# A change to a kernel

A Trainium2 kernel in raw Bass. Each change is traced through the code before it is run; then its result is given, and at the end why.

## The inputs

From the reference program:

~~~python
D_MODEL = 1024
BATCH = 1
SEQ = 512
DEPTH = 1
SSM_EXPAND = 2
D_INNER = SSM_EXPAND * D_MODEL
SSM_HEAD_DIM = 64
SSM_HEADS = D_INNER // SSM_HEAD_DIM
SSM_GROUPS = 8
SSM_HPG = SSM_HEADS // SSM_GROUPS
SSM_STATE = 128
SSM_CONV = 4
SSM_CHUNK = 128
SSM_XBC = D_INNER + 2 * SSM_GROUPS * SSM_STATE
ATT_HEAD_DIM = 64
ATT_HEADS = D_MODEL // ATT_HEAD_DIM
ATT_KV_GROUPS = 4
ATT_HPG = ATT_HEADS // ATT_KV_GROUPS
D_ATT = ATT_HEADS * ATT_HEAD_DIM
CMP_LEN = 32
CMP_STRIDE = 16
CMP_HIDDEN = 256
SEL_BLOCK = 64
SEL_TOPK = 16
WINDOW = 512
Q_BLOCK = 128
ROPE_THETA = 500000.0
ROPE_DIM = ATT_HEAD_DIM // 4
MLP_HIDDEN = 4 * D_MODEL
NORM_EPS = 1e-6
NEG = -1e30
BIG = 1e30
SPLIT_SIZES = (D_INNER, SSM_XBC, SSM_HEADS, D_ATT, 6 * ATT_KV_GROUPS * ATT_HEAD_DIM, 3 * ATT_HEADS, 2 * D_MODEL)
SPLIT_POINTS = tuple(int(v) for v in np.cumsum(SPLIT_SIZES)[:-1])
IN_COLS = sum(SPLIT_SIZES)
kernel_name = 'hybrid_ssd_nsa_gated_block'
~~~

The reference program's inputs, by name, type and shape:

~~~text
x: float32 [1, 512, 1024]
positions: int32 [1, 512]
g_norm_mix: float32 [1, 1024]
w_in: float32 [1, 1024, 10832]
conv_w: float32 [1, 4, 4096]
conv_b: float32 [1, 4096]
dt_bias: float32 [1, 32]
a_log: float32 [1, 32]
d_skip: float32 [1, 32]
g_ssm_norm: float32 [1, 2048]
w_ssm_branch: float32 [1, 2048, 1024]
cmp_pe_k: float32 [1, 32, 64]
cmp_pe_v: float32 [1, 32, 64]
w_cmp_k1: float32 [1, 2048, 256]
w_cmp_k2: float32 [1, 256, 64]
w_cmp_v1: float32 [1, 2048, 256]
w_cmp_v2: float32 [1, 256, 64]
w_attn_branch: float32 [1, 1024, 1024]
w_o: float32 [1, 1024, 1024]
g_norm_mlp: float32 [1, 1024]
w_up: float32 [1, 1024, 4096]
w_down: float32 [1, 4096, 1024]
g_norm_final: float32 [1024]
~~~

## The kernel

This version passes the check below. Parts that the changes do not touch are left out, as marked.

~~~python
from contextlib import ExitStack
import numpy as np
import concourse.bass as bass
from concourse import mybir
F32 = mybir.dt.float32
F32R = mybir.dt.float32r
BF16 = mybir.dt.bfloat16
I32 = mybir.dt.int32
ALU = mybir.AluOpType
ACT = mybir.ActivationFunctionType
AX = mybir.AxisListType
P = 128
S = 512
D = 1024
KT = D // P
NC = S // P
D_INNER = 2048
HEADS = 32
GROUPS = 8
HPG = HEADS // GROUPS
# ... lines 21 to 23 left out
HD = 64
# ... lines 25 to 49 left out
K_ID, K_TRI, K_STRI, K_PERM, K_CB, K_CM, K_F = 0, 128, 256, 384, 512, 640, 768
# ... lines 51 to 83 left out
        self.eng, self.sem, self.n, self.base = eng, sem, 0, 0
# ... lines 85 to 90 left out
        self.before, self.per = self.n, per
# ... lines 92 to 95 left out
def build(nc, a, out):
    ctx = ExitStack()
    with ctx:
        sem_names = {}
        def sem(name):
            return ctx.enter_context(nc.semaphore(name))
        at = [16512]
        def sb(name, shape, dt=F32, offset=None):
            size = 4 if dt in (F32, F32R, I32) else 2
            nbytes = (int(np.prod(shape[1:])) * size + 31) // 32 * 32
            where = at[0] if offset is None else offset
            if offset is None:
                at[0] += nbytes
            assert where + nbytes <= 229344, (name, where + nbytes)
            return nc.alloc_sbuf_tensor_at(name, list(shape), dt, offset=where)
        cst = sb("cst", [P, K_N])
        ident = cst[:, K_ID:K_ID + P]
        tri = cst[:, K_TRI:K_TRI + P]
        stri = cst[:, K_STRI:K_STRI + P]
        perm = cst[:, K_PERM:K_PERM + P]
        cmask = cst[:, K_CM:K_CM + 128].rearrange("p (t k) -> p t k", t=NC)
        ones = sb("ones", [P, P])
        mean_ssm = sb("mean_ssm", [P, P])
        ident_bf = sb("ident_bf", [P, P], BF16)
        causal_bf = sb("causal_bf", [P, P], BF16)
        vt = sb("vt", [P, 240])
        eps_col = sb("eps_col", [P, 8])
        stat = sb("stat", [P, 16])
# ... lines 124 to 131 stand in the diff
        wlo = [sb(f"wlo{i}", [P, KT * P], F32R) for i in range(2)]
        h_hi = sb("h_hi", [P, KT, S], F32R)
        h_lo = sb("h_lo", [P, KT, S], F32R)
        o_hi_at = at[0]
        o_hi = sb("o_hi", [P, KT, S], F32R)
        o_lo_at = at[0]
        o_lo = sb("o_lo", [P, KT, S], F32R)
        region = at[0]
# ... lines 140 to 148 left out
        at[0] = region
# ... lines 150 to 153 left out
        vtok = sb("vtok", [P, 2, NC, KVG * HD])
        assert at[0] <= region + 2 * 4 * NC * D
        at[0] = region + 2 * 4 * NC * D + 4 * D + 8 * 4 * S + 3 * 4 * S
        w1c = sb("w1c", [P, 2, 16, CMP_HID], offset=at[0] - 0)
        at[0] += 32768
        w2c_at = at[0]
        w2c = sb("w2c", [P, 2, 2, 2, HD])
        rope_at = at[0]
        ropeC = sb("ropeC", [P, S])
# ... lines 163 to 169 stand in the diff
        at[0] = region + 2 * 4 * NC * D
        kc = sb("kc", [P, 2, P])
        cbias = sb("cbias", [P, NC, 32])
        rtmp = sb("rtmp", [P, S])
        hid_at = at[0]
# ... lines 175 to 177 left out
        assert at[0] <= region + 2 * 4 * NC * D + 4 * D + 8 * 4 * S
        at[0] = hid_at
# ... lines 180 to 186 left out
        at[0] = kcx_at
# ... lines 188 to 190 left out
        at[0] = region + 2 * 4 * NC * D + 4 * D + 8 * 4 * S + 3 * 4 * S
# ... lines 192 to 198 left out
        prob += [sb(f"prob{4 + i}", [P, S], offset=vtmp_at + 4 * S * i) for i in range(2)]
        q_s = sb("q_s", [P, 4, S], offset=o_lo_at)
        pT = [sb("pT0", [P, 4, 2 * S], offset=o_hi_at + 4 * S), sb("pT1", [P, 4, 2 * S], offset=q_at)]
        at[0] = region
        y_hi = sb("y_hi", [P, 2 * KT, S], F32R)
        y_lo = sb("y_lo", [P, 2 * KT, S], F32R)
        after_y = at[0]
        grp = sb("grp", [P, 6, S])
        xdt = sb("xdt", [P, NC, HPG * HD])
        xdd_at = at[0]
# ... lines 209 to 219 stand in the diff
        sq = xdt[:].rearrange("p (j c) n -> p j (c n)", j=2)
        rs = btok[:].rearrange("p c n -> p (c n)")
        at[0] = after_y
        m_hi = sb("m_hi", [P, KT, S], F32R)
        m_lo = sb("m_lo", [P, KT, S], F32R)
        sig = sb("sig", [P, 2, S])
        mt = sb("mt", [P, 2, S])
        mix_end = at[0]
        at[0] = region
# ... lines 229 to 233 left out
        at[0] = after_y
# ... lines 235 to 237 left out
        at[0] = mix_end
        gfin = sb("gfin", [P, D])
        stat2 = sb("stat2", [P, 2, 24])
        V_CW, V_CB, V_GMIX, V_GSSM, V_GMLP, V_PE, V_D = 0, 128, 160, 168, 184, 192, 224
        bank = [ctx.enter_context(nc.psum_tensor(f"bank{i}", [P, 512], F32)) for i in range(8)]
# ... lines 243 to 292 left out
        kvc_ready = sem("kvc_ready")
# ... lines 294 to 313 left out
        pT_dve = sem("pT_dve")
        pv_done = sem("pv_done")
        o_done = sem("o_done")
        vcd_zeroed = sem("vcd_zeroed")
# ... lines 318 to 327 stand in the diff
        conv_ready = sem("conv_ready")
        z_ready = sem("z_ready")
        x_turned = sem("x_turned")
        b_turned = sem("b_turned")
# ... lines 332 to 340 left out
        eo_summed = sem("eo_summed")
# ... lines 342 to 344 left out
        ysq_ready = sem("ysq_ready")
        yms_done = sem("yms_done")
# ... lines 347 to 434 left out
        def wait_sum(eng, n, sums, done):
            if n < NC - 1:
                eng.wait_ge(sum_done, sums + (n + 1))
# ... lines 438 to 441 left out
        def _(sp):
# ... lines 443 to 460 left out
            sp.dma_start(pos_i[:], a["positions"].to_broadcast([P, S])).then_inc(small_loaded, 16)
# ... lines 462 to 477 left out
            for rr in range(2):
                for j in range(4):
# ... lines 480 to 483 left out
                    for e in range(2):
                        head = rr * 2 + ((2 * pp + e) * R + r2)
                        sp.dma_start(dst[:, :, e, :], columns(w_in, 0, head * HD + C_Q, HD)).then_inc(raw_loaded[j % 2], 16)
# ... lines 487 to 498 left out
            def rows(weight, row, half):
                return weight[bass.ds(row, 2 * P), half * 512:(half + 1) * 512].rearrange("(k p) n -> p k n", p=P)
            for j in range(8):
                load(U_WO + j, j % 2, rows(a["w_o"][0], (j % 4) * 2 * P, j // 4))
                if j == 2:
                    sp.wait_ge(unit_done, U_WO)
                    sp.dma_start(x1[:], a["x"][0].rearrange("(c p) n -> p c n", p=P)).then_inc(x1_loaded, 16)
                    sp.dma_start(gfin[:], a["g_norm_final"].rearrange("(a n) -> a n", a=1).to_broadcast([P, D])).then_inc(gfin_loaded, 16)
# ... lines 507 to 525 left out
        def _(pool):
            nc.gpsimd.memset(ones[:], 1.0).then_inc(ones_set, 1)
            nc.gpsimd.memset(mean_ssm[:], GROUPS / D_INNER).then_inc(ones_set, 1)
            nc.gpsimd.memset(eps_col[:], EPS).then_inc(ones_set, 1)
            def low(slot):
                nc.gpsimd.tensor_tensor(wlo[slot][:], raw[slot][:], whi[slot][:].bitcast(F32),
                                        ALU.subtract).then_inc(wlo_ready, 1)
# ... lines 533 to 536 left out
            for n in range(PAIRS):
                rr, i, g, br = pair(n)
                pool.wait_ge(over_sum_ready, n + 1)
                for r2 in range(2):
                    at_step = 2 * n + r2
                    column = 16 * (br + 1) + g * R + 2 * rr + r2
                    rows = prob[at_step % 6][:, 0:width(n)]
                    nc.gpsimd.tensor_scalar(rows, rows, rsum[:, at_step % 8:at_step % 8 + 1], gate[:, i, column:column + 1],
                                            ALU.mult, ALU.mult).then_inc(prob_ready, 1)
# ... lines 546 to 550 left out
        def _(act):
# ... lines 552 to 569 left out
            for k in range(KT):
                act.wait_ge(xn_turned, k + 1)
                nc.scalar.activation(h_hi[:, k, :], h_bank(k)[:], ACT.Copy,
                                     scale=vt[:, V_GMIX + k:V_GMIX + k + 1]).then_inc(hhi_ready, 1)
# ... lines 574 to 582 left out
            nc.scalar.activation(small[:, 2:3], small[:, 1:2], ACT.Exp).then_inc(dt_exp, 1)
            act.wait_ge(dt_neg, 1)
            nc.scalar.activation(dtw[:, 2, :], dtw[:, 1, :], ACT.Exp).then_inc(dt_exp, 1)
# ... lines 586 to 589 left out
            for j in range(12):
# ... lines 591 to 613 left out
                if j == 4:
                    act.wait_ge(dec_summed, 1)
                    nc.scalar.activation(decs[:].rearrange("p a c h -> p (a c h)"), bank[3][:, 0:256],
                                         ACT.Exp).then_inc(dec_ready, 1)
# ... lines 618 to 627 left out
            def high_q(u):
                act.wait_ge(q_ready, u + 1)
                for e in range(2):
                    rows = slice(e * HD, (e + 1) * HD)
                    nc.scalar.activation(q_hl[rows, 2 * u + e, :], vtmp[rows, u % 2, :], ACT.Copy).then_inc(qhi_ready, 1)
            for u in range(8):
# ... lines 634 to 638 left out
                nc.scalar.activation(q_s[:, u % 4, :], bank[u % 2][:], ACT.Copy,
                                     scale=float(HD) ** -0.5).then_inc(q_copied, 1)
# ... lines 641 to 643 left out
            def cmp_exp(c):
                act.wait_ge(cs_centred, c + 1)
                nc.scalar.activation(cp[:, 1], cp[:, 0], ACT.Exp).then_inc(cs_exp, 1)
# ... lines 647 to 668 left out
            def copy_turned(n):
                rr = pair(n)[0]
                if narrow(n):
                    if n % 2:
                        return
                    to = pT[rr][:, 2 * (n % 2):2 * (n % 2) + 2, 0:width(n)]
                else:
                    to = pT[rr][:, 2 * (n % 2), 0:width(n)]
# ... lines 677 to 684 left out
                nc.scalar.activation(to, src, ACT.Copy).then_inc(pT_act, 1)
# ... lines 686 to 711 left out
            def norm_root(g, sums=2):
                act.wait_ge(yms_done, g + 1)
                nc.scalar.activation(rs, bank[sums][:], ACT.Ln, bias=eps_col[:, 0:1]).then_inc(yln_ready, 1)
                act.wait_ge(yln_ready, g + 1)
                nc.scalar.activation(rs, rs, ACT.Exp, scale=-0.5).then_inc(yrs_ready, 1)
# ... lines 717 to 720 left out
            def squares(g):
                for j in range(2):
                    act.wait_ge(y_gated, g * 2 + (j + 1))
                    nc.scalar.activation(sq[:, j, :], yt[:, j, :], ACT.Square).then_inc(ysq_ready, 1)
            def group(g, first):
# ... lines 726 to 729 left out
                def conv_first(j):
                    nc.scalar.activation(grp[:, j, :], bank[j % 2][:], ACT.Identity,
                                         scale=vt[:, bass.ds(tile_of(j) + (V_CW + 3 * 32), 1)],
                                         bias=vt[:, bass.ds(tile_of(j) + V_CB, 1)]).then_inc(conv_begun, 1)
                def conv_silu(j):
                    act.wait_ge(conv_summed, g * 4 + (j + 1))
# ... lines 736 to 743 stand in the diff
                conv_first(0)
                for j in range(1, 4):
                    arrive(j)
                    conv_first(j)
                    seg_exp(j - 1)
                    if first:
# ... lines 750 to 767 left out
                for j in range(2):
                    act.wait_ge(eo_summed, g * 2 + (j + 1))
                    nc.scalar.activation(eo[:, j, :], bank[6 + j][:, P:S], ACT.Exp).then_inc(eo_ready, 1)
# ... lines 771 to 798 left out
            def second_half(i, order, ready, count, src, sem_to):
                def scale(n):
                    c = order[n]
                    act.wait_ge(n2_rstd[i], n + 1)
                    nc.scalar.activation(xn2[:, c, 0:512], src[:, c, 0:512], ACT.Copy,
                                         scale=stat2[:, i, 12 + c:13 + c]).then_inc(sem_to, 1)
                act.wait_ge(n2_pre[i], 1)
                for n, c in enumerate(order):
# ... lines 807 to 809 left out
                    nc.scalar.activation(stat2[:, i, 16 + c:17 + c], stat2[:, i, 8 + c:9 + c], ACT.Sqrt,
                                         scale=1.0 / D, bias=stat2[:, i, 4 + c:5 + c]).then_inc(n2_rms[i], 1)
# ... lines 812 to 824 left out
            for k in range(KT):
                act.wait_ge(xn2_turned, k + 1)
                nc.scalar.activation(h_hi[:, k, :], h2_bank(k)[:], ACT.Copy,
                                     scale=vt[:, V_GMLP + k:V_GMLP + k + 1]).then_inc(h2hi_ready, 1)
                if k == 3:
                    split_wo(7)
            def quarter(q, last):
                def split_mlp(j):
                    split_next(q * 128 + (MLP_LANDED + 16 * (j // 2 + 1)), q * 16 + (U_MLP + j + 1), j % 2)
                for j in range(9):
                    if j < 8:
                        split_mlp(j)
                        nc.scalar.activation(rel[:, j % 2, :], bank[2 + j % 2][:], ACT.Relu).then_inc(relu_ready, 1)
# ... lines 838 to 853 left out
        def _(dve):
# ... lines 855 to 857 left out
            V.tensor_copy(ident_bf[:], ident).then_inc(masks_ready, 1)
            V.tensor_copy(causal_bf[:], cst[:, K_CB:K_CB + P]).then_inc(masks_ready, 1)
            for c in range(NC):
# ... lines 861 to 863 left out
                V.tensor_scalar(xn[:, c, :], x_sb[:, c, :], stat[:, 12 + c:13 + c], None,
                                ALU.mult).then_inc(xn_ready, 1)
# ... lines 866 to 868 left out
            for k in range(KT):
                dve.wait_ge(hhi_ready, k + 1)
                V.scalar_tensor_tensor(h_lo[:, k, :], h_bank(k)[:], vt[:, V_GMIX + k:V_GMIX + k + 1],
                                       h_hi[:, k, :].bitcast(F32), ALU.mult, ALU.subtract).then_inc(hlo_ready, 1)
# ... lines 873 to 895 left out
            V.tensor_scalar(ropeS[:], ropeS[:], cst[:, K_F + 1:K_F + 2], None, ALU.mult).then_inc(rope_ready, 1)
            dve.wait_ge(unit_done, 1)
            V.tensor_scalar(dtw[:, 0, :], bank[0][0:HEADS, :], small[:, 0:1], None, ALU.add).then_inc(unit_read[0], 1)
            dve.wait_ge(unit_read[0], 1)
            V.scalar_tensor_tensor(dtw[:, 1, :], dtw[:, 0, :], -1.0, dtw[:, 0, :],
                                   ALU.mult, ALU.min).then_inc(dt_neg, 1)
            dve.wait_ge(dt_exp, 2)
            V.tensor_scalar(dtw[:, 3, :], dtw[:, 2, :], 1.0, None, ALU.add).then_inc(dt_one, 1)
# ... lines 904 to 918 left out
            V.scalar_tensor_tensor(dtw[:, 1, :], dtw[:, 0, :], 0.0, dtw[:, 7, :], ALU.max, ALU.add).then_inc(dt_ready, 1)
            dve.wait_ge(dt_ready, 1)
            V.tensor_scalar(dtw[:, 4, :], dtw[:, 1, :], small[:, 2:3], -1.0, ALU.mult, ALU.mult).then_inc(dt_ready, 1)
            def blocks(i):
# ... lines 923 to 927 left out
                for jj in range(16):
                    V.tensor_scalar(blk[:, jj, 0:KVG * CMP].rearrange("p (g k) -> p g k", g=KVG),
                                    kcx[:, i, :, 2 * jj:2 * jj + 16 * (CMP - 1) + 1:16],
                                    vt[:, V_PE + 16 * i + jj:V_PE + 16 * i + jj + 1], None,
                                    ALU.add).then_inc(blk_ready, 1)
            for j in range(12):
# ... lines 934 to 945 left out
                elif kind in (2, 4):
# ... lines 947 to 955 left out
                    step(V.tensor_tensor(rtmp[:], bank[6 + pp][:], ropeS[:], ALU.mult))
                    step(V.tensor_tensor(kT[:, b, pp, :], kT[:, b, pp, :], ropeC[:], ALU.mult))
                    step.wait()
                    V.tensor_tensor(kT[:, b, pp, :], kT[:, b, pp, :], rtmp[:], ALU.add).then_inc(k_ready, 1)
                if j == 1:
                    dve.wait_ge(dt_turned, 1)
                    V.tensor_copy(dtT[:].rearrange("p a c h -> p (a c h)"), bank[2][:, 0:256]).then_inc(dtT_ready, 1)
                if j == 2:
                    dve.wait_ge(ag_turned, 1)
                    V.tensor_copy(gate[:].rearrange("p c n -> p (c n)"), bank[4][:, 0:192]).then_inc(gate_ready, 1)
# ... lines 966 to 976 stand in the diff
                    for e in range(2):
# ... lines 978 to 984 stand in the diff
                                  hv.unsqueeze(2).to_broadcast([P, 8, 4, 32])).then_inc(hidr_ready, 1)
                    step(V.tensor_scalar(cbias[:], cmask, -1.0, -NEG, ALU.add, ALU.mult))
            dve.wait_ge(kvc_summed, 2)
            V.memset(vcd[:], 0.0).then_inc(vcd_zeroed, 1)
            dve.wait_ge(vcd_zeroed, 1)
            for m in range(4):
                rows, two = slice(32 * m, 32 * m + 32), m // 2 * 2
                V.tensor_copy(vcd[rows, two:two + 2, m % 2 * HD:(m % 2 + 1) * HD],
                              bank[3][rows, two * HD:(two + 2) * HD].rearrange("p (g d) -> p g d", g=2)).then_inc(kvc_ready, 1)
            step.wait()
            for n, b in enumerate((1, 0)):
                for e in range(2):
                    rows = slice(e * HD, (e + 1) * HD)
                    dve.wait_ge(kkhi_ready, 4 * n + 2 * e + 2)
                    for to in (e, 1 - e):
                        V.tensor_tensor(kk[b][1][to * HD:(to + 1) * HD, e:KVG:2, :], kT[rows, b, :, :],
                                        kk[b][0][rows, e:KVG:2, :].bitcast(F32), ALU.subtract).then_inc(kklo_ready, 1)
            def cos_q(u):
# ... lines 1003 to 1005 left out
                V.scalar_tensor_tensor(vtmp[:, u % 2, :], bank[u % 2][:], float(HD) ** -0.5, ropeC[:],
                                       ALU.mult, ALU.mult).then_inc(q_cos_ready, 1)
            def rope_q(u):
# ... lines 1009 to 1015 left out
                V.tensor_tensor(roped, roped, rtmp[:], ALU.add).then_inc(q_ready, 1)
            def low_q(u):
                for e in range(2):
                    rows = slice(e * HD, (e + 1) * HD)
                    dve.wait_ge(qhi_ready, 2 * u + e + 1)
                    V.tensor_tensor(q_hl[(1 - e) * HD:(2 - e) * HD, 2 * u + e, :], vtmp[rows, u % 2, :],
                                    q_hl[rows, 2 * u + e, :].bitcast(F32), ALU.subtract).then_inc(qlo_ready, 1)
            def cmp_read(rr, pp):
                dve.wait_ge(cs_ready, rr * 2 + (pp + 1))
                for e in range(2):
                    V.tensor_tensor(cs[:, rr, e, :, 2 * pp:2 * pp + 2],
                                    bank[4 + pp][:].rearrange("p (i h e k) -> p i h e k", i=NC, e=2, k=32)[:, :, :, e],
                                    cbias[:].unsqueeze(2).to_broadcast([P, NC, 2, 32]),
                                    ALU.add).then_inc(cs_read, 1)
            def cmp_centre(c):
# ... lines 1031 to 1037 left out
                V.tensor_tensor(cp[:, 0].rearrange("p (e h) k -> p e h k", e=2), cs[:, rr, :, i],
                                cst8[:, 3, :].rearrange("p (e h) -> p e h", e=2).unsqueeze(3).to_broadcast([P, 2, 4, 32]),
                                ALU.subtract).then_inc(cs_centred, 1)
            def cmp_probs(c):
# ... lines 1042 to 1053 left out
                V.tensor_tensor(cp[:, 2], cp[:, 0], cst8[:, 2, :].unsqueeze(2).to_broadcast([P, 8, 32]),
                                ALU.mult).then_inc(cp_ready, 1)
# ... lines 1056 to 1087 left out
            def low_out(a):
# ... lines 1089 to 1091 left out
                V.tensor_tensor(o_lo[where], bank[6 + a % 2][:, 0:P], o_hi[where].bitcast(F32),
                                ALU.subtract).then_inc(olo_ready, 1)
# ... lines 1094 to 1123 left out
            low_out(PAIRS // 2 - 1)
            def normed_y(g):
                dve.wait_ge(y_gated, g * 2 + 2)
                dve.wait_ge(yrs_ready, g + 1)
# ... lines 1128 to 1133 stand in the diff
                    dve.wait_ge(yhi_ready, g * 2 + (j + 1))
                    dve.wait_ge(yn_ready, g * 2 + (j + 1))
# ... lines 1136 to 1142 stand in the diff
                    dve.wait_ge(yo_done, g * 2 + (j + 1))
                    steps(V.tensor_tensor(eo[:, j, :], bank[4 + j][:, P:S], eo[:, j, :], ALU.mult))
                    steps.wait()
                    steps(V.tensor_tensor(yt[:, j, P:S], yt[:, j, P:S], eo[:, j, :], ALU.add))
                    dve.wait_ge(unit_read[j], g + Z_READ)
                    steps.wait()
                    V.tensor_tensor(yt[:, j, :], yt[:, j, :], grp[:, 4 + j, :], ALU.mult).then_inc(y_gated, 1)
# ... lines 1150 to 1162 stand in the diff
                    for back in range(1, CONV):
                        ins = V.scalar_tensor_tensor(
                            grp[:, j, back:S], bank[j % 2][:, 0:S - back],
                            vt[:, bass.ds(tile + (V_CW + (CONV - 1 - back) * 32), 1)],
                            grp[:, j, back:S], ALU.mult, ALU.add)
                        if back < CONV - 1:
                            ins.then_inc(conv_step, 1)
# ... lines 1170 to 1175 stand in the diff
                if not first:
                    gated(g - 1)
# ... lines 1178 to 1185 stand in the diff
                conv(3)
                if not first:
                    low_y(g - 1)
                for n in range(2):
                    dve.wait_ge(x_turned, g * 2 + (n + 1))
                    src = bank[2 + n][:].rearrange("p (c h d) -> p c h d", c=2, h=HPG)
                    V.tensor_tensor(xdt[:, 2 * n:2 * n + 2].rearrange("p c (h d) -> p c h d", h=HPG), src,
                                    dtT[:, 0, 2 * n:2 * n + 2, heads].unsqueeze(3).to_broadcast([P, 2, HPG, HD]),
                                    ALU.mult).then_inc(xdt_ready, 1)
                    w = 2 - n
                    V.tensor_tensor(xdd[:, 2 * n:2 * n + w].rearrange("p c (h d) -> p c h d", h=HPG), src[:, 0:w],
                                    dd[:, 2 * n:2 * n + w, heads].unsqueeze(3).to_broadcast([P, w, HPG, HD]),
                                    ALU.mult).then_inc(xdd_ready, 1)
                dve.wait_ge(cb_done, g + 1)
                V.tensor_tensor(cbm[:], bank[5][:].rearrange("p (c l) -> p c l", c=NC),
                                tri.unsqueeze(1).to_broadcast([P, NC, P]), ALU.mult).then_inc(cbm_ready, 1)
                dve.wait_ge(cbm_ready, g + 1)
                for c in range(NC):
                    dve.wait_ge(dec_exp, g * 4 + (c + 1))
                    V.tensor_tensor(mdec[:, c], mdec[:, c], cbm[:, c, :].unsqueeze(1).to_broadcast([P, HPG, P]),
                                    ALU.mult).then_inc(mdec_ready, 1)
                dve.wait_ge(st_done, g + 1)
                V.tensor_copy(prev[:, 0, :], bank[4][:, 0:256]).then_inc(prev_ready, 1)
                for c in range(1, NC - 1):
# ... lines 1210 to 1214 left out
                    V.tensor_tensor(prev[:, c, :], prev[:, c, :], bank[4 + c // 2][:, (c % 2) * 256:(c % 2) * 256 + 256],
                                    ALU.add).then_inc(prev_ready, 1)
                for j in range(2):
                    dve.wait_ge(yd_done, g * 2 + (j + 1))
                    steps(V.scalar_tensor_tensor(yt[:, j, :], grp[:, j, :], vt[:, bass.ds(g * 2 + (V_D + j), 1)],
                                                 bank[2 + j][:], ALU.mult, ALU.add))
                assert steps.n == (4 if first else 8)
            group(0, first=True)
            with dve.Fori(1, GROUPS) as g:
                group(g, first=False)
            dve.sem_inc(mlo_ready, 2)
            steps.n, steps.base = 0, GROUPS * 8 - 4
            gated(GROUPS - 1)
            normed_y(GROUPS - 1)
            low_y(GROUPS - 1)
            with dve.Fori(0, 4) as m:
                for t in range(2):
                    dve.wait_ge(mix_sig, m * 4 + (2 * t + 2))
                    dve.wait_ge(mlo_ready, m * 2 + (t + 2))
                    for i, done in ((1, 3), (0, 5)):
                        dve.wait_ge(unit_done, m * 10 + (U_MIX + 5 * t + done))
                        V.tensor_tensor(mt[:, i, :], bank[4 * t + 3 - i][:], sig[:, i, :], ALU.mult).then_inc(mix_part, 1)
                    dve.wait_ge(mix_part, m * 4 + (2 * t + 2))
                    V.tensor_tensor(mt[:, 0, :], mt[:, 0, :], mt[:, 1, :], ALU.add).then_inc(mix_sum, 1)
                    where = bass.ds(m * 2 + t, 1)
                    dve.wait_ge(mhi_ready, m * 2 + (t + 1))
                    V.tensor_tensor(m_lo[:, where, :], mt[:, 0:1, :], m_hi[:, where, :].bitcast(F32),
                                    ALU.subtract).then_inc(mlo_ready, 1)
            dve.sem_inc(down_added, 4)
            dve.wait_ge(x1_loaded, 16)
            def before_roots(i):
                dve.wait_ge(n2_sumsq[i], NC)
                V.tensor_scalar(stat2[:, i, 4:8], stat2[:, i, 0:4], 1.0 / D, EPS, ALU.mult, ALU.add).then_inc(n2_pre[i], 1)
# ... lines 1248 to 1252 left out
            def normed(n):
                c = WO_ORDER[n]
                V.tensor_scalar(xn2[:, c, 512:D], x1[:, c, 512:D], one_over(0, n, c), None, ALU.mult).then_inc(xn2_ready, 1)
            for half in range(2):
                for n, c in enumerate(WO_ORDER):
                    cols = slice(half * 512, half * 512 + 512)
                    wait_sum(dve, n, 3 * half, U_WO + 4 * half + 4)
                    V.tensor_tensor(x1[:, c, cols], bank[4 * half + c][:], x1[:, c, cols], ALU.add).then_inc(x1_ready, 1)
# ... lines 1261 to 1265 left out
            for k in range(KT):
                dve.wait_ge(h2hi_ready, k + 1)
                V.scalar_tensor_tensor(h_lo[:, k, :], h2_bank(k)[:], vt[:, V_GMLP + k:V_GMLP + k + 1],
                                       h_hi[:, k, :].bitcast(F32), ALU.mult, ALU.subtract).then_inc(h2lo_ready, 1)
            def final(n):
                c = DOWN_ORDER[n]
                V.scalar_tensor_tensor(xn2[:, c, 512:D], x1[:, c, 512:D], one_over(1, n, c), gfin[:, 512:D],
                                       ALU.mult, ALU.mult).then_inc(out_ready, 1)
            def quarter(q, last):
                for j in range(9):
                    if j < 8:
# ... lines 1277 to 1279 left out
                        V.tensor_tensor(uf[:, j % 2, :], rel[:, j % 2, :], rel[:, j % 2, :], ALU.mult).then_inc(uf_ready, 1)
                    if j:
                        dve.wait_ge(uhi_ready, q * 8 + j)
                        V.tensor_tensor(u_lo[:, j - 1, :], uf[:, (j - 1) % 2, :], u_hi[:, j - 1, :].bitcast(F32),
                                        ALU.subtract).then_inc(ulo_ready, 1)
                for half in range(2):
                    cols = slice(half * 512, half * 512 + 512)
                    for n, c in enumerate(DOWN_ORDER):
                        wait_sum(dve, n, q * 6 + (6 + 3 * half), q * 16 + (U_MLP + 8 + 4 * half + 4))
                        V.tensor_tensor(x1[:, c, cols], bank[4 * (1 - half) + c][:], x1[:, c, cols],
                                        ALU.add).then_inc(down_added, 1)
                        if last and half and n:
                            final(n - 1)
                    if last and half == 0:
                        before_roots(1)
                        dve.wait_ge(gfin_loaded, 16)
                        for n, c in enumerate(DOWN_ORDER):
                            dve.wait_ge(down_added, 4 + 3 * 2 * NC + (n + 1))
                            V.tensor_tensor(xn2[:, c, 0:512], x1[:, c, 0:512], gfin[:, 0:512],
                                            ALU.mult).then_inc(xg_ready, 1)
# ... lines 1300 to 1304 left out
        def _(pe):
            T = nc.tensor
# ... lines 1307 to 1341 left out
            def swap(src, bank_to, signal):
                T.matmul(bank_to[:], perm, src, start=True, stop=True).then_inc(signal, 1)
# ... lines 1344 to 1370 left out
            for j in range(12):
# ... lines 1372 to 1382 left out
                if j == 2:
                    pe.wait_ge(unit_read[1], 1)
                    for c in range(NC):
                        mm = T.transpose(bank[4][:, c * 48:(c + 1) * 48], ag[:, c * P:(c + 1) * P],
                                         ident[0:48, 0:48])
# ... lines 1388 to 1390 left out
                    dta = dtT[:, 1].rearrange("p c h -> p (c h)")
                    T.matmul(bank[3][:, 0:P], stri, dta, start=True, stop=True)
                    T.matmul(bank[3][:, P:2 * P], ones[:], dta, start=True, stop=True).then_inc(dec_summed, 1)
                if j in (5, 9):
# ... lines 1395 to 1400 stand in the diff
                    pe.wait_ge(hid_ready, 1)
                    for half in range(2):
                        mm = T.matmul(bank[2][:, 0:P], w2c[:, 0, half].rearrange("p e d -> p (e d)"),
                                      hid[:, 0, half].rearrange("p g k -> p (g k)"), start=(half == 0), stop=(half == 1))
                    mm.then_inc(kvc_summed, 1)
                if j == 11:
                    pe.wait_ge(hidr_ready, 1)
                    for g in range(KVG):
                        for half in range(2):
                            mm = T.matmul(bank[3][:, g * HD:(g + 2) * HD], hidr[:, half, g].rearrange("p e k -> p (e k)"),
# ... lines 1411 to 1467 left out
            def turn_cmp(c):
                pe.wait_ge(cp_ready, c + 1)
                to = turn_to(cmp_no[c])
# ... lines 1471 to 1474 left out
            def turn(n):
                i = pair(n)[1]
                for r2 in range(2):
                    pe.wait_ge(prob_ready, 2 * n + r2 + 1)
                    if r2 == 0 or not narrow(n):
                        to = turn_to(turn_no[n][r2])
# ... lines 1481 to 1486 left out
            def weigh(n):
# ... lines 1488 to 1501 left out
                if br:
                    c = 4 * rr + i
                    pe.wait_ge(*copied[cmp_no[c]])
                    pe.wait_ge(kvc_ready, 6)
# ... lines 1506 to 1508 left out
            pe.wait_ge(kvc_ready, 6)
# ... lines 1510 to 1531 left out
            def from_state(g):
                pe.wait_ge(prev_ready, g * 3 + 3)
                for j in range(2):
                    for c in range(1, NC):
                        mm = T.matmul(bank[4 + j][:, c * P:(c + 1) * P], prev[:, c - 1, j * P:(j + 1) * P],
# ... lines 1537 to 1546 stand in the diff
                        pe.wait_ge(unit_read[j], g + Z_READ - 1)
                    else:
# ... lines 1549 to 1565 stand in the diff
                    from_state(g - 1)
                for j in range(1, 4):
                    group_unit(j)
                    seg(j)
                    if j == 2 and not first:
                        norm_sum(g - 1)
                group_unit(4)
                if not first:
# ... lines 1574 to 1594 left out
                for c in range(NC - 1):
                    mm = T.matmul(bank[4 + c // 2][:, (c % 2) * 256:(c % 2) * 256 + 256], btok[:, c, :], xdd[:, c, :],
                                  start=True, stop=True)
                mm.then_inc(st_done, 1)
                pe.wait_ge(mdec_ready, g * 4 + 4)
                for j in range(2):
                    for c in range(NC):
                        for e in range(2):
                            h = 2 * j + e
# ... lines 1604 to 1614 stand in the diff
            def product(u, slot, to, hi, lo, k0, start, stop, landing=None):
                pe.wait_ge(whi_ready, u + 1)
                for k in range(KT):
                    if landing is not None:
                        pe.wait_ge(landing, k + 1)
                    for n, part in enumerate((hi, lo)):
                        T.matmul(to[:], whi[slot][:, k * P:(k + 1) * P], part[:, k0 + k, :],
                                 start=(start and k == 0 and n == 0), stop=False)
                pe.wait_ge(wlo_ready, u + 1)
                for k in range(KT):
# ... lines 1625 to 1654 left out
            def mix(m, first):
                for t in range(2):
                    pe.wait_ge(mlo_ready, m * 2 + (t + 1))
                    for i, (hi, lo, k0, start, stop) in enumerate((
# ... lines 1659 to 1661 left out
                        if first and j in (3, 4):
                            pe.wait_ge(ylo_ready, GROUPS if j == 3 else 2 * GROUPS)
# ... lines 1664 to 1666 left out
                        if first and j == 1:
                            pe.wait_ge(eo_ready, 2 * GROUPS)
                            norm_sum(GROUPS - 1, sums=6)
            pe.wait_ge(unit_read[0], U_Q // 2 + GROUPS)
            pe.wait_ge(unit_read[1], U_Q // 2 + GROUPS)
# ... lines 1672 to 1674 left out
            for j in range(8):
                half, kb = divmod(j, 4)
                if kb == 3 and half == 0:
                    pe.wait_ge(mlo_ready, KT + 2)
                elif kb == 0 and half == 0:
                    pe.wait_ge(mlo_ready, KT + 1)
# ... lines 1681 to 1726 left out
~~~

## The check

Each version is built for the chip and then run in the instruction-level simulator with its race detector on. The run must end, and the outputs must be finite and agree with the reference within bounds. A version can fail by a data race, a semaphore race, a deadlock, NaN or inf, wrong values, a read of memory that it has not written, or a refusal by the build. The simulator fills memory that was never written with NaN and refuses most reads of bytes that still belong to an earlier tile. The race detector takes semaphore waits and drains, with what follows from them, as order. Queue order serves between TensorE's matmuls and transposes, except in the row-tile case below; on another engine it does not order a compute instruction's write after an earlier compute instruction's read, whatever the distance. It also counts as data races, when nothing orders them, two engines on one PSUM bank and 32-partition quadrant, reads included; two matmuls from different row tiles of one tiling mode into one bank and quadrant; and two Pool instructions in which different Q7 cores both read or both write the same 16 partitions, the cores being counted from each operand's start partition. A wait on an engine's compute instruction covers its earlier compute instructions. Most reads of SBUF or PSUM bytes last written under another tensor's name are refused, padding included.

## Change 1, to the kernel above

~~~diff
--- before.py
+++ after.py
@@ -124,8 +124,8 @@
         gate = sb("gate", [P, NC, 48])
         dtT = sb("dtT", [P, 2, NC, HEADS])
         decs = sb("decs", [P, 2, NC, HEADS])
-        dta_parts = sb("dta_parts", [P, 2, NC, HEADS], F32R)
-        stri_r = sb("stri_r", [P, P], F32R)
+        decay_rows = sb("decay_rows", [P, S], F32R)
+        pick = sb("pick", [P, HEADS])
         dd = sb("dd", [P, NC, HEADS])
         raw = [sb(f"raw{i}", [P, KT * P]) for i in range(2)]
         whi = [sb(f"whi{i}", [P, KT * P], F32R) for i in range(2)]
@@ -163,7 +163,10 @@
         ropeS = sb("ropeS", [P, S])
         pos_at = at[0]
         pos_i = sb("pos_i", [P, S], I32)
+        rt_at = at[0]
         rt = sb("rt", [P, 3, S])
+        dta_wide = sb("dta_wide", [P, NC, P], offset=rt_at)
+        decay_hi = sb("decay_hi", [P, S], F32R, offset=rt_at + 4 * S)
         vtmp_at = at[0]
         vtmp = sb("vtmp", [P, 2, S])
         cmp_end = at[0]
@@ -209,11 +212,10 @@
         xdd = sb("xdd", [P, NC - 1, HPG * HD])
         btok = sb("btok", [P, NC, N_STATE])
         cbm = sb("cbm", [P, NC, P])
-        seg_hi = sb("seg_hi", [P, HPG, P], F32R)
-        seg_lo = sb("seg_lo", [P, HPG, P], F32R)
+        picked = [sb(f"picked{i}", [P, HPG, P], F32R) for i in range(2)]
         mdec = sb("mdec", [P, NC, HPG, P])
         prev = sb("prev", [P, NC - 1, HPG * HD])
-        dtab = sb("dtab", [P, NC - 1, HPG * HD])
+        pick_wide = sb("pick_wide", [P, HPG, HD], F32R)
         yt = sb("yt", [P, 2, S])
         eo = sb("eo", [P, 2, (NC - 1) * P], offset=xdd_at)
         ssm_end = at[0]
@@ -318,10 +320,15 @@
         ohi_ready = sem("ohi_ready")
         olo_ready = sem("olo_ready")
         segr_ready = sem("segr_ready")
-        dta_split = sem("dta_split")
+        seg_heads = sem("seg_heads")
+        dta_spread = sem("dta_spread")
+        decay_summed = sem("decay_summed")
+        decay_split = sem("decay_split")
+        sq_summed = sem("sq_summed")
         seg_summed = sem("seg_summed")
         dec_exp = sem("dec_exp")
-        dtab_ready = sem("dtab_ready")
+        dec_read = sem("dec_read")
+        pick_ready = sem("pick_ready")
         conv_begun = sem("conv_begun")
         conv_step = sem("conv_step")
         conv_summed = sem("conv_summed")
@@ -736,8 +743,10 @@
                     nc.scalar.activation(grp[:, j, :], grp[:, j, :], ACT.Silu).then_inc(conv_ready, 1)
                 def seg_exp(c):
                     act.wait_ge(seg_summed, g * 4 + (c + 1))
-                    nc.scalar.activation(mdec[:, c].rearrange("p h l -> p (h l)"), bank[6 + c % 2][:],
-                                         ACT.Exp).then_inc(dec_exp, 1)
+                    fall = mdec[:, c].rearrange("p h l -> p (h l)")
+                    nc.scalar.activation(fall, bank[6 + c % 2][:], ACT.Relu, scale=-1.0).then_inc(dec_read, 1)
+                    act.wait_ge(dec_read, g * 4 + (c + 1))
+                    nc.scalar.activation(fall, fall, ACT.Exp, scale=-1.0).then_inc(dec_exp, 1)
                 arrive(0)
                 if not first:
                     act.wait_ge(ssm_steps, g * 8 - 4)
@@ -966,11 +975,6 @@
                 if j == 4:
                     dve.wait_ge(dec_ready, 1)
                     step(V.tensor_tensor(dd[:], dtT[:, 0], decs[:, 0], ALU.mult))
-                    V.tensor_copy(stri_r[:], stri).then_inc(dta_split, 1)
-                    V.tensor_copy(dta_parts[:, 0], dtT[:, 1]).then_inc(dta_split, 1)
-                    dve.wait_ge(dta_split, 2)
-                    V.tensor_tensor(dta_parts[:, 1], dtT[:, 1], dta_parts[:, 0].bitcast(F32),
-                                    ALU.subtract).then_inc(dta_split, 1)
                 if j == 8:
                     dve.wait_ge(kvc_summed, 1)
                     dve.wait_ge(hid_zeroed, 2)
@@ -978,7 +982,25 @@
                         V.tensor_copy(kc[e * HD:(e + 1) * HD, :, 32 * e:32 * e + 32],
                                       bank[2][e * HD:(e + 1) * HD, 0:P].rearrange("p (m e k) -> p m e k", m=2, e=2)[:, :, e],
                                       ).then_inc(kvc_ready, 1)
+                if j == 8:
+                    V.memset(dta_wide[:, :, 0:HD], 0.0).then_inc(dta_spread, 1)
+                    for part in range(2):
+                        V.tensor_scalar(dta_wide[:, :, HD + HEADS * part:HD + HEADS * (part + 1)], dtT[:, 1], -1.0, None,
+                                        ALU.mult).then_inc(dta_spread, 1)
+                    step(V.tensor_scalar(pick[0:HD, :], ident[0:HD, 0:HEADS], 0.0, None, ALU.mult))
+                    for part in range(2):
+                        rows = slice(HD + HEADS * part, HD + HEADS * (part + 1))
+                        step(V.tensor_scalar(pick[rows, :], ident[rows, rows], -1.0, None, ALU.mult))
                 if j == 10:
+                    dve.wait_ge(decay_summed, 1)
+                    lower = slice(HD + HEADS, P)
+                    V.tensor_copy(decay_rows[0:HD, :].rearrange("p (c l) -> p c l", c=NC),
+                                  ones[0:HD, :].unsqueeze(1).to_broadcast([HD, NC, P])).then_inc(decay_split, 1)
+                    V.tensor_copy(decay_rows[HD:HD + HEADS, :], bank[2][HD:HD + HEADS, :]).then_inc(decay_split, 1)
+                    V.tensor_copy(decay_hi[lower, :], bank[2][lower, :]).then_inc(decay_split, 1)
+                    dve.wait_ge(decay_split, 3)
+                    V.tensor_tensor(decay_rows[lower, :], bank[2][lower, :], decay_hi[lower, :].bitcast(F32),
+                                    ALU.subtract).then_inc(decay_split, 1)
                     dve.wait_ge(hid_ready, 2)
                     hv = hid[:, 1].rearrange("p h g k -> p (h g) k")
                     V.tensor_copy(hidr[:].rearrange("p h g e k -> p (h g) e k"),
@@ -1128,6 +1150,9 @@
                 for j in range(2):
                     V.scalar_tensor_tensor(yt[:, j, :], yt[:, j, :], vt[:, bass.ds(g * 2 + (V_GSSM + j), 1)], rs,
                                            ALU.mult, ALU.mult).then_inc(yn_ready, 1)
+            def sum_squares(g):
+                dve.wait_ge(ysq_ready, g * 2 + 2)
+                V.tensor_tensor(sq[:, 0, :], sq[:, 0, :], sq[:, 1, :], ALU.add).then_inc(sq_summed, 1)
             def low_y(g):
                 for j in range(2):
                     where = bass.ds(g * 2 + j, 1)
@@ -1136,7 +1161,7 @@
                     V.tensor_tensor(y_lo[:, where, :], yt[:, j:j + 1, :], y_hi[:, where, :].bitcast(F32),
                                     ALU.subtract).then_inc(ylo_ready, 1)
             steps = Steps(dve, ssm_steps)
-            dve.wait_ge(dta_split, 3)
+            dve.wait_ge(decay_split, 4)
             def gated(g):
                 for j in range(2):
                     dve.wait_ge(eo_ready, g * 2 + (j + 1))
@@ -1150,13 +1175,19 @@
             def group(g, first):
                 steps.n, steps.base = 0, 0 if first else g * 8 - 4
                 heads = bass.ds(g * HPG, HPG)
+                def seg_heads_now():
+                    if not first:
+                        dve.wait_ge(seg_summed, g * 4)
+                    for to in picked:
+                        V.tensor_scalar(to[HD:P], pick[HD:P, heads].unsqueeze(2).to_broadcast([HD, HPG, P]), -1.0, None,
+                                        ALU.mult).then_inc(seg_heads, 1)
                 def seg_operand(c):
-                    if c or not first:
-                        dve.wait_ge(seg_summed, g * 4 + c)
-                    for part, to in enumerate((seg_hi, seg_lo)):
-                        V.tensor_tensor(to[:], tri.unsqueeze(1).to_broadcast([P, HPG, P]),
-                                        dta_parts[:, part, c, heads].bitcast(F32).unsqueeze(2).to_broadcast([P, HPG, P]),
-                                        ALU.mult).then_inc(segr_ready, 1)
+                    if c >= 2:
+                        dve.wait_ge(seg_summed, g * 4 + (c - 1))
+                    V.tensor_tensor(picked[c % 2][0:HD],
+                                    decay_rows[HD:P, c * P:(c + 1) * P].bitcast(F32).unsqueeze(1).to_broadcast([HD, HPG, P]),
+                                    pick[HD:P, heads].unsqueeze(2).to_broadcast([HD, HPG, P]),
+                                    ALU.mult).then_inc(segr_ready, 1)
                 def conv(j):
                     tile = g * 2 + j if j < 2 else g + (16 if j == 2 else 24)
                     dve.wait_ge(conv_begun, g * 4 + (j + 1))
@@ -1170,6 +1201,7 @@
                             dve.wait_ge(conv_step, g * 8 + (j * 2 + back))
                         else:
                             ins.then_inc(conv_summed, 1)
+                seg_heads_now()
                 seg_operand(0)
                 seg_operand(1)
                 conv(0)
@@ -1178,8 +1210,11 @@
                 seg_operand(2)
                 conv(1)
                 seg_operand(3)
-                V.tensor_copy(dtab[:].rearrange("p c (h d) -> p c h d", h=HPG),
-                              dtT[:, 1, 1:NC, heads].unsqueeze(3).to_broadcast([P, NC - 1, HPG, HD])).then_inc(dtab_ready, 1)
+                if not first:
+                    sum_squares(g - 1)
+                if not first:
+                    dve.wait_ge(eo_summed, g * 2)
+                V.tensor_copy(pick_wide[:], pick[:, heads].unsqueeze(2).to_broadcast([P, HPG, HD])).then_inc(pick_ready, 1)
                 conv(2)
                 if not first:
                     normed_y(g - 1)
@@ -1395,6 +1430,12 @@
                     hidden(j // 9)
                 if j in (5, 6, 9, 10):
                     swap_k(j // 8, (j - 1) % 2)
+                if j == 10:
+                    pe.wait_ge(dta_spread, 3)
+                    pe.wait_ge(kvc_ready, 2)
+                    for c in range(NC):
+                        mm = T.matmul(bank[2][:, c * P:(c + 1) * P], dta_wide[:, c, :], tri, start=True, stop=True)
+                    mm.then_inc(decay_summed, 1)
                 if j in (7, 8, 11):
                     turn_v(j // 10, (j - 1) % 2)
                 if j == 7:
@@ -1537,10 +1578,8 @@
                                       grp[:, 3, c * P:(c + 1) * P], start=True, stop=True)
                     mm.then_inc(yo_done, 1)
             def norm_sum(g, sums=2):
-                for j in range(2):
-                    pe.wait_ge(ysq_ready, g * 2 + (j + 1))
-                    mm = T.matmul(bank[sums][:], mean_ssm[:], sq[:, j, :], start=(j == 0), stop=(j == 1))
-                mm.then_inc(yms_done, 1)
+                pe.wait_ge(sq_summed, g + 1)
+                T.matmul(bank[sums][:], mean_ssm[:], sq[:, 0, :], start=True, stop=True).then_inc(yms_done, 1)
             def group(g, first):
                 def group_unit(j):
                     if j < 2:
@@ -1549,17 +1588,16 @@
                         pe.wait_ge(conv_summed, g * 4 + (j - 1))
                     unit(g * 6 + (U_SSM + j), j % 2)
                 def seg(c):
-                    pe.wait_ge(segr_ready, g * 8 + (2 * c + 2))
+                    pe.wait_ge(segr_ready, g * 4 + (c + 1))
+                    pe.wait_ge(seg_heads, g * 2 + 2)
                     if c >= 2:
-                        pe.wait_ge(dec_exp, g * 4 + (c - 1))
+                        pe.wait_ge(dec_read, g * 4 + (c - 1))
                     elif first:
                         pe.wait_ge(olo_ready, PAIRS // 2)
                     else:
                         pe.wait_ge(eo_ready, g * 2 - 1 + c)
-                    for part in (seg_hi, seg_lo):
-                        mm = T.matmul(bank[6 + c % 2][:], stri_r[:], part[:].rearrange("p h l -> p (h l)"),
-                                      start=(part is seg_hi), stop=(part is seg_lo))
-                    mm.then_inc(seg_summed, 1)
+                    T.matmul(bank[6 + c % 2][:], decay_rows[:, c * P:(c + 1) * P], picked[c % 2][:].rearrange("p h l -> p (h l)"),
+                             start=True, stop=True).then_inc(seg_summed, 1)
                 group_unit(0)
                 seg(0)
                 if not first:
@@ -1604,11 +1642,10 @@
                             mm = T.matmul(bank[2 + j][e * HD:(e + 1) * HD, c * P:(c + 1) * P],
                                           xdt[:, c, h * HD:(h + 1) * HD], mdec[:, c, h, :], start=True, stop=True)
                     mm.then_inc(yd_done, 1)
+                pe.wait_ge(pick_ready, g + 1)
                 for j in range(2):
-                    for c in range(1, NC):
-                        mm = T.matmul(bank[6 + j][:, c * P:(c + 1) * P], dtab[:, c - 1, j * P:(j + 1) * P], tri,
-                                      start=True, stop=True)
-                    mm.then_inc(eo_summed, 1)
+                    T.matmul(bank[6 + j][:, P:S], pick_wide[:, 2 * j:2 * j + 2].rearrange("p h d -> p (h d)"),
+                             decay_rows[:, P:S], start=True, stop=True).then_inc(eo_summed, 1)
             group(0, first=True)
             with pe.Fori(1, GROUPS) as g:
                 group(g, first=False)
~~~

### Trace

1. Hunks in order.
- Tables: `dta_parts`, `stri_r` go; `decay_rows` [P,S] F32R and `pick` [P,32] come.
- Over `rt`: `dta_wide` (2048 B at `rt_at`) and `decay_hi` (at `rt_at + 2048`).
- SSM region: `seg_hi`/`seg_lo` become `picked[0..1]`, and `dtab` (3072 B) becomes `pick_wide` (1024 B).
- Semaphores: `seg_heads`, `dta_spread`, `decay_summed`, `decay_split`, `sq_summed`, `dec_read`, `pick_ready` are new; `dta_split`, `dtab_ready` are removed.
- ScalarE `seg_exp`: Relu with scale -1, then Exp with scale -1 in place in `mdec`.
- VectorE j == 4 loses the split; j == 8 builds `dta_wide` and `pick`; j == 10 fills `decay_rows` from bank 2.
- VectorE: `sum_squares` is defined, and the wait moves to `decay_split` 4.
- VectorE `group`: `seg_heads_now`, a new `seg_operand`, a `sum_squares(g - 1)` call, and `pick_wide` in place of `dtab`.
- TensorE j == 10: four matmuls into bank 2.
- TensorE `norm_sum`: one matmul after `sq_summed`. `seg`: one matmul. The `eo` sums: one matmul per j.

2. Does the new algebra give the same decay? Bank 2 row m holds the sum over k of `dta_wide[k,m]*tri[k,l]`, which is -cum[l] for head m-64 (or m-96) and zero for m < 64. `decay_rows` therefore holds ones in 0:64, the high part of -cum in 64:96, and the low part in 96:128. `pick` is 0 in 0:64 and -identity in 64:96 and in 96:128. `picked[0:64]` is (-cum[l]) times -1, so +cum[l] by head, and `picked[64:128]` is +identity. The product is cum[l] - cum[s]. Relu(-x) followed by Exp(-y) gives exp(cum[l]-cum[s]) for l >= s, and 1 elsewhere, where `cbm` masks it with `tri`. For `eo`, (-1)(-cum) = cum. The values hold.

3. Are the new operands written and legal? `pick` rows 0:64, 64:96 and 96:128 are all written. `dta_wide` columns 0:64, 64:96 and 96:128 are written by three instructions, matching `pe.wait_ge(dta_spread, 3)`. `seg_operand` reads two SBUF inputs that both start at partition 64, so the Trainium skill's different-quadrant hang for VectorE (page "VectorE: DVE Perf Modes") does not apply. `decay_hi` is read only in rows 96:128, which were written under that name, after `dve.wait_ge(decay_split, 3)`. The fourth increment meets the later wait for 4.

4. Bank 2 at j == 10: can TensorE overwrite what VectorE still reads? `pe.wait_ge(kvc_ready, 2)` follows both `kc` copies. The subtraction out of bank 2 precedes the `hidr` copy on VectorE, and j == 11 waits on `hidr_ready`. The banks used by `hidden` and `turn_v` stand in lines left out. The wait on `decay_summed` at VectorE j == 10 is fed by TensorE j == 10, whose shown waits (3 and 2) are met from VectorE j == 8, so no cycle shows there.

5. `picked` reuse. For g=0, c=0 and 1 write fresh slots. c=2 waits for `seg_summed` 1 and c=3 for 2, so `seg(0)` and `seg(1)` have read their slots. For g=1, `seg_heads_now` waits for 4. TensorE waits `segr_ready` g*4+c+1 (one increment per c) and `seg_heads` g*2+2 (two per group). At g=7 these are 29..32 and 16, against totals of 32 and 16. These counts agree.

6. `dec_read`: one increment per chunk. `seg(2)` waits for g*4+1 and `seg(3)` for g*4+2, which are the Relu reads of banks 6 and 7. The Exp waits on its own Relu. `pick_wide` is rewritten after `eo_summed` g*2, with two increments per group, and `pick_ready` reaches g+1. Closed.

7. `sq_summed`: who increments it, and how often? The only increment is in `sum_squares(g)`. Its only printed call is inside `group`, as `if not first: sum_squares(g - 1)`. `group(0, first=True)` makes no call. `dve.Fori(1, GROUPS)` runs g = 1..7 and calls it for 0..6. At g=1 the semaphore goes to 1, at g=4 to 4, at g=7 to 7.

8. Its waits: `norm_sum(g)` does `pe.wait_ge(sq_summed, g + 1)`. In `group`, g=1 calls `norm_sum(0)` and needs 1; g=7 calls `norm_sum(6)` and needs 7. Both are met, since VectorE reaches `sum_squares` before `conv(2)` and `normed_y`. The last call is in `mix`: `norm_sum(GROUPS - 1, sums=6)`, which is `norm_sum(7)` and needs 8.

9. Does the VectorE tail supply the eighth? After the loop the printed lines run without a gap: `dve.sem_inc(mlo_ready, 2)`, `steps.n, steps.base = 0, GROUPS * 8 - 4`, `gated(GROUPS - 1)`, `normed_y(GROUPS - 1)`, `low_y(GROUPS - 1)`. No hunk touches them. Could a helper hide the call? `gated` ends at `y_gated`. `normed_y` starts with waits on `y_gated` and `yrs_ready`, then multiplies; no line of it sums squares. `sum_squares(7)` is never issued.

10. Consequence: TensorE stops in `mix` at `sq_summed >= 8` with the value at 7. `yms_done` then stays at 7, so ScalarE's `norm_root(7)`, which needs 8, cannot pass and `yrs_ready` never reaches 8. VectorE stands in `normed_y(7)` at `dve.wait_ge(yrs_ready, g + 1)`. Nothing else increments the semaphore, so this holds on every schedule. In the old code TensorE waited directly on ScalarE's `ysq_ready`, which the tail still satisfied.

11. Remaining place: the shorter `pick_wide` moves `yt`. From `after_y`: `grp` 12288, `xdt` 16384, `xdd` 19456, `btok` 21504, `cbm` 23552, `picked` 27648, `mdec` 35840, `prev` 38912, `pick_wide` 39936. So `yt` is 39936..44032, and it started at 41984 before. The mixing buffers end at 16384 + 16384 + 4096 + 4096 = 40960, so `mt[:, 1]` (38912..40960) now overlaps `yt[:, 0]`. VectorE reads `yt` in `low_y(7)` and then writes `mt[:, 1]` after `unit_done` U_MIX + 3, while the printed `ylo_ready` waits belong to products 3 and 4. ScalarE's waits before `mix_sig` are left out. That is a possible race, but it lies after `normed_y(7)`, which VectorE never gets past.

12. Weighing: the missing eighth `sq_summed` increment is certain, rests on printed lines alone, and is met before the `mt`/`yt` overlap. Other counts and the arithmetic agree. The forecast is a hang: TensorE, ScalarE and VectorE waiting for ever at the start of the mixing phase.

Verdict before the run: it deadlocks (chance of passing: 2 in 100).

### Result

The version deadlocked.

~~~text
DeadlockException: Deadlock detected!
simulate(): machine quiescent with 43 timeline(s) still parked — deadlock:
  core 0 I-1843: parked on SemWait { wait: SyncWait { sync_type: semaphore, id: 104, ant_name: Some("unit_done"), wait_mode: sem_ge_imm, wait_value: Some(73), wait_reg: None }, receive_overhead_ns: 4 }
  core 0 I-3727: parked on SemWait { wait: SyncWait { sync_type: semaphore, id: 215, ant_name: Some("yrs_ready"), wait_mode: sem_ge_imm, wait_value: Some(8), wait_reg: None }, receive_overhead_ns: 7 }
  core 0 I-7067: parked on SemWait { wait: SyncWait { sync_type: semaphore, id: 187, ant_name: Some("sq_summed"), wait_mode: sem_ge_imm, wait_value: Some(8), wait_reg: None }, receive_overhead_ns: 29 }
[cut]
~~~

## Why change 1 failed

Another version passed the same check. Against the failing version:

~~~diff
--- before.py
+++ after.py
@@ -216,6 +216,7 @@
         mdec = sb("mdec", [P, NC, HPG, P])
         prev = sb("prev", [P, NC - 1, HPG * HD])
         pick_wide = sb("pick_wide", [P, HPG, HD], F32R)
+        at[0] = max(at[0], after_y + 2 * 4 * KT * S + 2 * 2 * 4 * S)
         yt = sb("yt", [P, 2, S])
         eo = sb("eo", [P, 2, (NC - 1) * P], offset=xdd_at)
         ssm_end = at[0]
@@ -1260,6 +1261,7 @@
             dve.sem_inc(mlo_ready, 2)
             steps.n, steps.base = 0, GROUPS * 8 - 4
             gated(GROUPS - 1)
+            sum_squares(GROUPS - 1)
             normed_y(GROUPS - 1)
             low_y(GROUPS - 1)
             with dve.Fori(0, 4) as m:
~~~

The message parks one instruction on `sq_summed` at 8 and one on `yrs_ready` at 8. `sq_summed` rises only in `sum_squares`, whose one call is `sum_squares(g - 1)` under `if not first`. Group 0 makes no call, and `dve.Fori(1, GROUPS)` gives seven, for groups 0 to 6. The VectorE tail runs `gated(GROUPS - 1)`, then `normed_y(GROUPS - 1)`. In `mix`, TensorE calls `norm_sum(GROUPS - 1, sums=6)`, which waits for `g + 1` = 8 with the value at 7.

So `yms_done` stays at 7, and ScalarE's `norm_root` cannot supply the eighth `yrs_ready` for which VectorE waits in `normed_y(7)`. The park on `unit_done` at 73 is likely a follower; the message does not link it.

The added `sum_squares(GROUPS - 1)` before `normed_y` supplies the eighth increment and the summed squares that the matmul reads, a real cure. The earlier `norm_sum` waited on ScalarE's `ysq_ready`, which also rises for the last group. The deciding rule comes from the code: a wait for 8 needs eight increments. A chip would hang too, since the skill page on hangs names an unsatisfiable semaphore wait as a usual cause.

The other added line starts `yt` at or beyond `after_y + 40960`, past the end of `mt`. It does not bear on this message.

The trace in hindsight. The forecast was right, by the real cause. Steps 7 to 9 decided it: seven calls, a wait for 8, and a tail with no call. The message confirms the waits for 8 on `sq_summed` and `yrs_ready` in steps 8 and 10; it does not print the values reached. 

Step 11's sums recount: `yt` begins at 39936 and `mt` ends at 40960, a 1024-byte overlap. The passing version does not have it, because its added line pads to 32768 + 8192 = 40960. Whether the overlap alone would race is not run. That doubt rested on left-out ScalarE waits, as step 4 rested partly on unseen bank uses; the pass of the repaired version raises no fault from the latter in the simulator.

To carry over. When a software-pipelined loop gains a stage called for `g - 1`, check that the tail after the loop also calls it for the last group, by counting its increments against the last wait. When a buffer ahead of others in an overlaid region shrinks, recompute what the moved buffers now overlap.
